# A change to a kernel

A Trainium2 kernel in raw Bass. Each change is traced through the code before it is run; then its result is given, and at the end why.

## The inputs

From the reference program:

~~~python
D_MODEL = 1024
BATCH = 1
SEQ = 256
DEPTH = 1
HEAD_DIM = 64
SCALE = HEAD_DIM ** -0.5
EPS = 1e-6
NEG = -1e30
DIL_PAIRS = ((128, 1), (512, 4), (2048, 16))
N_DIL_GROUPS = len(DIL_PAIRS)
HEADS_A = 8
WIDTH_A = N_DIL_GROUPS * HEADS_A * HEAD_DIM
OUT_A = HEADS_A * HEAD_DIM
ROT_DIM_A = HEAD_DIM // 4
THETA_PARTIAL = 500000.0
HEADS_B_Q = 8
HEADS_B_KV = 2
WIDTH_B_Q = HEADS_B_Q * HEAD_DIM
WIDTH_B_KV = HEADS_B_KV * HEAD_DIM
OUT_B = WIDTH_B_Q
Q_BLOCK = 128
GRID_W = 64
THETA_AXIAL = 10000.0
N_BRANCHES = 2
IN_COLS = 3 * WIDTH_A + WIDTH_B_Q + 2 * WIDTH_B_KV + N_BRANCHES * D_MODEL
N_EXPERTS = 32
TOP_K = 4
D_FF = 1024
SWIGLU_LIMIT = 7.0
SWIGLU_ALPHA = 1.702
EXPERT_BLOCK = 128
DEPTH_2 = 2
N_MIXERS = 3
GDN_DK = 128
GDN_DV = 128
GDN_HEADS = D_MODEL // GDN_DK
GDN_CONV = 4
GDN_CHUNK = 64
GDN_QK = GDN_HEADS * GDN_DK
GDN_V = GDN_HEADS * GDN_DV
GDN_IN = 2 * GDN_QK + 2 * GDN_V + 2 * GDN_HEADS
MOBA_DH = 128
MOBA_HEADS = D_MODEL // MOBA_DH
MOBA_BLOCK = 256
def setup_inputs(seed=0):
    out = dict(first_inputs(seed))
    for name, value in second_inputs(seed + 1).items():
        if name != "x":
            out[name + "_2"] = value
    return out
def setup_inputs(seed=0):
    import zlib
    import numpy as np
    out = dict(_drawn_inputs(seed))
    spreads = {}
    factors = {'qn_a': 3.053,
     'kn_a': 5.092,
     'qn_b': 3.459,
     'b_gate_up': 4.705,
     'b_down': 5.343,
     'a_norm_g_2': 22.807}
    for name, (base, spread) in spreads.items():
        noise = np.random.default_rng([zlib.crc32(name.encode()), seed]).standard_normal(out[name].shape)
        drawn = base * np.exp(spread * noise) if base else spread * noise
        out[name] = jnp.asarray(drawn.astype(out[name].dtype))
    for name, factor in factors.items():
        out[name] = (out[name] * factor).astype(out[name].dtype)
    return out
~~~

## The kernel

This version passes the check below. Parts that the changes do not touch are left out, as marked.

~~~python
from contextlib import ExitStack
import numpy as np
import concourse.bass as bass
from concourse import mybir
F32 = mybir.dt.float32
F32R = mybir.dt.float32r
I32 = mybir.dt.int32
U32 = mybir.dt.uint32
ALU = mybir.AluOpType
ACT = mybir.ActivationFunctionType
AX = mybir.AxisListType.X
P = 128
S = 256
NT = S // P
D = 1024
KD = D // P
HD = 64
HA = 8
NG = 3
NE = 32
FF = 1024
# ... lines 22 to 27 left out
RING = 6
SLOT = 4096
FF2 = 2816
NEG = -1e30
def shape_constants():
    t = np.arange(P)
    ident = np.eye(P)
# ... lines 35 to 64 left out
    levels = []
# ... lines 66 to 73 left out
C_IDENT, C_TRI, C_TRIS, C_COUNT = 0, 128, 256, 384
# ... lines 75 to 87 left out
    def on(self, instruction):
        instruction.then_inc(self.sem, 1)
        self.count += 1
        return self.count
# ... lines 92 to 99 left out
def first_timeline():
    events, step = [], 0
# ... lines 102 to 104 left out
                events.append(("half", c, tile, half))
# ... lines 106 to 118 left out
OUT_LOAD = PROJ_LOAD + 2
PRE_LOADS = OUT_LOAD + 2
# ... lines 121 to 125 left out
FULL_LOADS = 2
# ... lines 127 to 138 left out
H2 = D // HD2
LOAD_QKV, LOAD_Z, LOAD_GDN_OUT = 0, 6, 8
# ... lines 141 to 153 left out
TURN_GDN = 16
TURN_LN1 = [20, 32]
TURN_MOBA_IN, TURN_MOBA_OUT = 24, 28
RAW_SLOTS = (1, 0)
def freed_after(load):
# ... lines 159 to 172 left out
    n, piece = divmod(i - 12, 3)
    if piece < 2:
        return None, 4 * layer + 2 * n + piece + 1
    return G_FFN[layer] + 24 + 2 * n + 2, None
LOAD_SHAPES = [(KD, 512)] * 10
for _layer in range(2):
    LOAD_SHAPES += [(KD, n) for n in FFN_CHUNKS for _ in range(2)]
    LOAD_SHAPES += [(b - a, 512) for _ in range(2) for a, b in W2_PARTS]
# ... lines 181 to 204 stand in the diff
    events, step, turned_heads = [], 0, 0
    for c, (kind, _) in enumerate(MOBA_CHUNKS):
        for tile in range(NT):
            events.append(("half", c, tile, 0))
            done = 2 * c + tile - 1
            if done >= 0 and MOBA_CHUNKS[done // 2][0] != "v":
                events.append(("turn_heads", done // 2, done % 2))
            if c >= 3 and step < 10:
                events.append(("attend", step))
# ... lines 214 to 216 left out
            events.append(("half", c, tile, 1))
# ... lines 218 to 233 left out
def program(nc, t, out):
    ctx = ExitStack()
    with ctx:
# ... lines 237 to 245 left out
        with ExitStack() as moe_scope:
            bias_parts = moe_scope.enter_context(nc.sbuf_tensor("bias_parts", [P, 2, 512], F32R))
            hot = moe_scope.enter_context(nc.sbuf_tensor("hot", [P, P], F32R))
        rows = sb("rows", [P, 2 * D])
# ... lines 250 to 254 left out
        with ExitStack() as first_scope:
            def sb1(name, shape):
                return first_scope.enter_context(nc.sbuf_tensor(name, shape, F32))
            ring = sb1("ring", [P, RING, SLOT])
# ... lines 259 to 270 left out
        ps = ctx.enter_context(nc.psum_tensor("ps", [P, 8, 512], F32))
        def area(at, *shape):
            n = int(np.prod(shape))
            ap = arena[:, at:at + n]
            if len(shape) == 2:
                return ap.rearrange("p (a b) -> p a b", b=shape[1])
            if len(shape) == 3:
                return ap.rearrange("p (a b c) -> p a b c", b=shape[1], c=shape[2])
            return ap
        ident = base[:, C_IDENT:C_IDENT + P]
        tri = base[:, C_TRI:C_TRI + P]
# ... lines 282 to 326 left out
        x_split, act_high_done, pre_cast, pre_split = map(sem, (
# ... lines 328 to 384 left out
        loaded2 = [sem(f"loaded_second{i}") for i in range(len(RAW_SLOTS))]
        split_ready, w2_used, hid_split, mb_inverted = map(
# ... lines 387 to 401 left out
            "moba_copied", "moba_heads", "moba_turned", "moba_in_place", "moba_scores",
            "moba_peak", "moba_probs", "moba_probs_turned", "moba_probsT", "moba_weighted",
            "moba_o"))
        levels = late[:, 0:7 * P].rearrange("p (l n) -> p l n", n=P)
        causal = late[:, 7 * P:9 * P]
# ... lines 407 to 413 stand in the diff
        o_gdn = area(8192, NT, D)
        X, XT, LT = area(10240, 4, 512), area(12288, 4, 512), area(15872, 4, 512)
        act_high, act_low = act_parts[:, 0], act_parts[:, 1]
        conv = area(10240, 2, S)
        unit_sq, unit = area(10752, 512), area(11264, 2, 512)
        decay = area(14336, 2, 512)
        level_ct, left = area(2048, 2, 512), area(3072, 2, 512)
# ... lines 421 to 426 stand in the diff
        ba, nab, lsp = (scratch[:, a:a + 32].rearrange("p (t n) -> p t n", t=NT) for a in (0, 32, 64))
        beta, lg = (scratch[:, a:a + 16].rearrange("p (t n) -> p t n", t=NT) for a in (96, 112))
        cum, e_cum = scratch[:, 128:144], scratch[:, 144:160]
        rest, k_scale = scratch[:, 160:168], scratch[:, 168:176]
# ... lines 431 to 434 left out
        o_ss, o_r = scratch[:, 0:16], scratch[:, 16:32]
# ... lines 436 to 453 left out
        def raw_place(load, k, n):
            return slot(RAW_SLOTS[load % len(RAW_SLOTS)], k, n)
        def part_place(load, part_, k, n):
            return split_w[load % 2][:, part_, 0:k * n].rearrange("p (k n) -> p k n", n=n)
# ... lines 458 to 471 left out
        def _(sync):
# ... lines 473 to 475 left out
            sync.dma_start(ident, t["base"][:, C_IDENT:C_IDENT + P]).then_inc(ident_in, 16)
# ... lines 477 to 494 left out
            def expert_chunk(e, c):
                src = w_gu[e, c] if c < 4 else w_dn[e, c - 4]
                s = slot_of(c)
                sync.dma_start(ring[:, s, :], src).then_inc(loaded[s], 16)
# ... lines 499 to 541 left out
        def _(pool):
# ... lines 543 to 554 left out
            def head_scales(m, n):
                pool.wait_ge(heads_summed, m + 1)
                at = 8 * (m % 2)
# ... lines 558 to 601 left out
        def _(pe):
# ... lines 603 to 628 left out
            def turn(r, tile, src):
                for b in range(2):
                    for j in range(4):
                        k = 4 * b + j
                        mm = pe.transpose(ps[:, 4 + 2 * tile + b, j * P:(j + 1) * P],
                                          src[:, tile, k * P:(k + 1) * P], ident)
                    mm.then_inc(turned, 1)
# ... lines 636 to 821 left out
            with pe.Fori(0, blocks) as b:
# ... lines 823 to 829 left out
                for c in range(4):
# ... lines 831 to 833 left out
                    for j in range(2):
                        for bank in (1, 2):
                            for n, half in enumerate((low, high)):
                                at = (bank - 1) * FF + n * 512
# ... lines 838 to 871 left out
            def split_wait(load, k, kn):
                if k in (0, kn // 2):
                    pe.wait_ge(split_ready, 2 * (load - LOAD_GDN_OUT) + 1 + (k >= kn // 2))
# ... lines 875 to 883 left out
            def tok(tile):
                s_ = slice(tile * P, (tile + 1) * P)
# ... lines 886 to 898 left out
            def four(bank, src):
                for j in range(4):
                    mm = pe.transpose(ps[:, bank, j * P:(j + 1) * P], src(j), ident)
                return mm
            for kind, n in GDN_TIMELINE:
                if kind == "conv":
                    g, load = G_QKV + n, LOAD_QKV + n // 4
                    pe.wait_ge(gemm_free[g % GB], g // GB)
                    pe.wait_ge(loaded2[load % len(RAW_SLOTS)], 16 * (load // len(RAW_SLOTS) + 1))
                    for k in range(KD):
                        at = P * (n % 4)
# ... lines 910 to 912 left out
                elif kind == "z":
                    g, load, tile = G_Z + n, LOAD_Z + n // 2, n % 2
                    pe.wait_ge(gemm_free[g % GB], g // GB)
                    pe.wait_ge(loaded2[load % len(RAW_SLOTS)], 16 * (load // len(RAW_SLOTS) + 1))
# ... lines 917 to 928 left out
                elif kind == "unit_turn":
                    which, half, tile = n // 4, (n // 2) % 2, n % 2
                    pe.wait_ge(silu_done, 8 * which + 4 * half + 4)
                    if n >= 2:
                        pe.wait_ge(un_ready, n - 1)
                    src = (qT, kT)[which]
                    four(4 + n % 2, lambda j: src[:, 4 * half + j, tile * P:(tile + 1) * P])\
                        .then_inc(un_turned, 1)
                elif kind == "unit_back":
                    pe.wait_ge(un_ready, n + 1)
                    if n >= 2:
# ... lines 940 to 982 stand in the diff
                    c = slice(j * P, (j + 1) * P)
                    mm = pe.matmul(ps[:, b, c], level_ct[:, n % 2, c], X[:, group, c], start=True,
                                   stop=True)
                mm.then_inc(iv_t1, 1)
            def both_products(n):
                group, b = n % 4, 4 * (n % 2)
                pe.wait_ge(iv_t1s, n + 1)
                if n >= 2:
                    pe.wait_ge(iv_x, 8 + n - 1)
# ... lines 992 to 998 left out
                mm.then_inc(iv_y, 1)
# ... lines 1000 to 1004 left out
            def batch(bank, lhs, rhs, wait):
                for s_, v_ in wait:
                    pe.wait_ge(s_, v_)
                for j in range(4):
                    c = slice(j * P, (j + 1) * P)
                    mm = pe.matmul(ps[:, bank, c], lhs(c), rhs(c), start=True, stop=True)
                mm.then_inc(fin_pe, 1)
            for half in range(2):
                batch(half, lambda c: XT[:, half, c], lambda c: vb[:, half, c],
                      [(iv_x, 8 + 24)])
            for half in range(2):
                batch(2 + half, lambda c: k_beta[:, half, c], lambda c: XT[:, 2 + half, c], [])
            for half in range(2):
                batch(4 + half, lambda c: XT[:, 2 + half, c], lambda c: vb[:, 2 + half, c], [])
            for half in range(2):
# ... lines 1020 to 1038 stand in the diff
            def feed_forward(layer):
                def turn_hidden(i):
                    j, tile = divmod(i, 2)
                    read_out(pe, G_FFN[layer] + 4 * j + 2 + tile)
                    if layer + i:
                        pe.wait_ge(hid_split, 12 * layer + i)
                    for c in range(FFN_CHUNKS[j] // P):
                        mm = pe.transpose(ps[:, 3, c * P:(c + 1) * P],
                                          hidden[:, i % 2, c * P:(c + 1) * P], ident)
# ... lines 1048 to 1060 left out
                for n in range(2):
                    for piece, (k0, k1) in enumerate(W2_PARTS):
# ... lines 1063 to 1068 left out
                        for tile in range(NT):
# ... lines 1070 to 1072 left out
                            s_ = slice(tile * P, (tile + 1) * P)
# ... lines 1074 to 1087 left out
            for event in MOBA_TIMELINE:
# ... lines 1089 to 1105 left out
                elif event[0] == "turn_heads":
# ... lines 1107 to 1110 left out
                    four(3, lambda j: heads_m[:, m % 2, j * P:(j + 1) * P]).then_inc(mb_turned, 1)
# ... lines 1112 to 1151 left out
        def _(act):
# ... lines 1153 to 1162 left out
            for tile in range(NT):
                for b in range(2):
                    s_ = (slice(None), slice(4 * b, 4 * b + 4), slice(tile * P, (tile + 1) * P))
                    act.wait_ge(turn_done, 2 * tile + b + 1)
                    act.activation(pre_high[s_], xT[s_], ACT.Copy).then_inc(act_high_done, 1)
            def cast_quarter(load, q):
# ... lines 1169 to 1179 left out
                s_ = slice(kn // 4 * q, kn // 4 * q + kn // 4)
# ... lines 1181 to 1184 left out
            for event in TIMELINE:
# ... lines 1186 to 1220 left out
                elif event[0] == "turn_heads":
# ... lines 1222 to 1225 left out
                    if kind == "kv_b":
                        dst, src = kT_b[:, s], ps[:, 3, 0:P]
                    else:
                        src = ps[:, 3, :].rearrange("p (j n) -> p j n", n=P)
# ... lines 1230 to 1233 left out
                elif event[0] == "attend":
# ... lines 1235 to 1238 left out
                    if i < UNITS:
# ... lines 1240 to 1242 left out
                        if i < PAIR_UNITS:
                            for kv in range(2):
                                ins = act.activation(probs[:, kv * S:(kv + 1) * S],
# ... lines 1246 to 1248 left out
                        else:
                            ins = act.activation(probs, probs, ACT.Exp, bias=neg_peak[:, 0:1],
                                                 scale=HD ** -0.5, accum_out=psum_[:, 0:1])
                        ins.then_inc(probs_ready, 1)
            for b in range(2):
                for tile in range(NT):
                    act.wait_ge(o_turned, 2 * b + tile + 1)
                    act.activation(oT_parts[:, 0, b, :, tile * P:(tile + 1) * P],
                                   ps[:, 4 + 2 * b + tile, :].rearrange("p (c s) -> p c s", s=P),
                                   ACT.Copy).then_inc(act_high_done, 1)
# ... lines 1259 to 1271 left out
            act.dma_start(late[:, 0:9 * P], t["late"]).then_inc(late_in, 16)
# ... lines 1273 to 1278 left out
            for tile in range(NT):
                for b in range(2):
                    act.wait_ge(turned, 4 + 2 * tile + b + 1)
                    act.activation(pre_high[:, 4 * b:4 * b + 4, tile * P:(tile + 1) * P],
                                   ps[:, 4 + 2 * tile + b, :].rearrange("p (k n) -> p k n", n=P),
                                   ACT.Copy).then_inc(act_high_done, 1)
# ... lines 1285 to 1305 left out
            with act.Fori(0, blocks) as b:
# ... lines 1307 to 1312 left out
                act.activation(y_e, ps[:, 3, :], ACT.Copy).then_inc(m_y, 1)
            for tile in range(NT):
                for b in range(2):
                    act.wait_ge(turned, TURN_X2 + 2 * tile + b + 1)
                    act.activation(actT[:, 4 * b:4 * b + 4, tile * P:(tile + 1) * P],
                                   ps[:, 4 + 2 * tile + b, :].rearrange("p (k n) -> p k n", n=P),
                                   ACT.Copy).then_inc(turn_done, 1)
# ... lines 1320 to 1325 left out
            for kind, n in GDN_TIMELINE:
                if kind == "conv":
                    read_out(act, G_QKV + n)
                    act.activation((qT, kT, vT)[n // 8][:, n % 8, :], conv[:, n % 2, :], ACT.Silu)\
                        .then_inc(silu_done, 1)
# ... lines 1331 to 1335 left out
                elif kind == "sums":
                    act.wait_ge(gd_cols, 1)
                    step.on(act.activation(e_cum, cum, ACT.Exp))
                    act.activation(k_scale, rest, ACT.Exp).then_inc(gd_decay, 1)
                elif kind == "unit_turn":
                    act.wait_ge(un_turned, n + 1)
                    if n:
                        act.wait_ge(un_summed, n)
                    act.activation(unit_sq, ps[:, 4 + n % 2, :], ACT.Square).then_inc(un_squared, 1)
                elif kind == "unit_back":
                    which, half, tile = n // 4, (n // 2) % 2, n % 2
                    act.wait_ge(un_back, n + 1)
# ... lines 1348 to 1370 stand in the diff
                    act.wait_ge(ln_square, i)
                act.activation(junk, res[:, i % 2, :], ACT.Square, bias=ln_mu[:, i % 2:i % 2 + 1],
                               accum_out=ln_var[:, i % 2:i % 2 + 1]).then_inc(ln_square, 1)
            def ln_load(place, g_name, b_name, layer):
                act.dma_start(ln_rows[place][:, 0, :], everyone(g_name, layer * D, D))\
                    .then_inc(ln_in, 16)
                act.dma_start(ln_rows[place][:, 1, :], everyone(b_name, layer * D, D))\
# ... lines 1378 to 1411 left out
            for event in MOBA_TIMELINE:
                if event[0] == "half" and event[3]:
# ... lines 1414 to 1417 left out
                    if kind == "v":
                        act.activation(v_m[:, tile, half * 512:(half + 1) * 512], ps[:, g % GB, :],
                                       ACT.Copy).then_inc(gemm_free[g % GB], 1)
                    else:
# ... lines 1422 to 1424 left out
                        act.activation(four_heads(heads_m[:, m % 2]), four_heads(ps[:, g % GB, :]),
                                       ACT.Copy).then_inc(mb_copied, 1)
# ... lines 1427 to 1436 left out
                elif event[0] == "attend":
# ... lines 1438 to 1447 left out
                    if 0 <= i - 1 < MOBA_UNITS:
# ... lines 1449 to 1453 left out
                        act.activation(probsT_m[:, 0:n], ps[:, 6, 0:n], ACT.Copy).then_inc(mb_pt, 1)
# ... lines 1455 to 1461 left out
        def _(dve):
            step = Signal(v_step)
            def after(n):
                dve.wait_ge(v_step, n)
            def turn_out(first, tile, gain, into=actT):
                for b in range(2):
                    dve.wait_ge(turned, first + 2 * tile + b + 1)
                    src = ps[:, 4 + 2 * tile + b, :].rearrange("p (k n) -> p k n", n=P)
                    dst = into[:, 4 * b:4 * b + 4, tile * P:(tile + 1) * P]
                    if gain is None:
                        ins = dve.tensor_copy(dst, src)
                    else:
                        ins = dve.tensor_tensor(dst, src, gain[:, 4 * b:4 * b + 4, None]
# ... lines 1475 to 1480 left out
            def split_half(load, half):
                k, n = LOAD_SHAPES[load]
                raw = len(RAW_SLOTS)
                if half == 0:
                    dve.wait_ge(loaded2[load % raw], 16 * (load // raw + 1))
                    if load >= LOAD_GDN_OUT + 2:
                        used_up(dve, load - 2)
                s_ = slice(half * (k // 2), k // 2 if half == 0 else k)
                split(part_place(load, 0, k, n)[:, s_, :], part_place(load, 1, k, n)[:, s_, :],
                      raw_place(load, k, n)[:, s_, :]).then_inc(split_ready, 1)
# ... lines 1491 to 1493 left out
            def turn_split(first, tile):
                for b in range(2):
                    dve.wait_ge(turned, first + 2 * tile + b + 1)
                    s_ = (slice(None), slice(4 * b, 4 * b + 4), slice(tile * P, (tile + 1) * P))
                    split(act_high[s_], act_low[s_],
                          ps[:, 4 + 2 * tile + b, :].rearrange("p (k n) -> p k n", n=P))\
                        .then_inc(turn_done, 1)
# ... lines 1501 to 1508 left out
            def low_quarter(load, q):
                kn, n = LOAD_K[load], LOAD_N[load]
                s_ = slice(kn // 4 * q, kn // 4 * q + kn // 4)
# ... lines 1512 to 1519 left out
            for i, gain in enumerate((qn_a, kn_a)):
                for g in range(NG):
                    at = (i * NG + g) * NT
# ... lines 1523 to 1809 left out
            def choose_weights(n):
# ... lines 1811 to 1817 left out
                for a in range(2):
                    ins = dve.tensor_reduce(weights[:, :, a, :],
                                            matchw.rearrange("p (t k) s -> p t s k", k=TOPK), AX,
                                            ALU.add)
                ins.then_inc(m_dup, 1)
            def next_slots():
                dve.tensor_scalar(slot_at, slot_at, float(-BLK), None, ALU.add).then_inc(m_g, 1)
            def hot_rows(n):
# ... lines 1826 to 1831 left out
                dve.tensor_scalar(bounds, bounds, -1.0, None, ALU.add).then_inc(hot_shifted, 1)
# ... lines 1833 to 1846 left out
            for q in (1, 3):
                low_rows = slice(NE * q, NE * q + NE)
                ins = dve.tensor_tensor(bias_parts[low_rows], raw_bias[low_rows],
                                        bias_parts[low_rows], ALU.subtract)
            ins.then_inc(bias_split, 1)
# ... lines 1852 to 1885 left out
            for tile in range(NT):
                for n in range(2):
                    x = res[:, tile, n * 512:(n + 1) * 512]
                    dve.tensor_tensor(x, ps[:, 4 + 2 * tile + n, :], x, ALU.add).then_inc(m_x2, 1)
# ... lines 1890 to 1892 left out
            for tile in range(NT):
                g = G_BA + tile
                dve.wait_ge(gemm_ready, g + 1)
                dve.tensor_tensor(ba[:, tile, :], ps[:, g % GB, 0:16], dt16, ALU.add)\
# ... lines 1897 to 1900 left out
                                     ALU.min).then_inc(gd_logits, 1)
            dve.wait_ge(gd_soft, 1)
            n = step.on(dve.scalar_tensor_tensor(lg, ba[:, :, 8:16], 0.0, lsp[:, :, 0:8], ALU.max,
                                                 ALU.add))
            after(n)
# ... lines 1906 to 1911 stand in the diff
                    x, y = ps[:, g % GB, 0:S], conv[:, n % 2, :]
                    dve.wait_ge(gemm_ready, g + 1)
                    if n >= 2:
                        dve.wait_ge(silu_done, n - 1)
                    c = step.on(dve.tensor_scalar(y, x, taps[:, 3, n:n + 1], None, ALU.mult))
                    for back in (1, 2, 3):
                        after(c)
                        ins = dve.scalar_tensor_tensor(y[:, back:], x[:, 0:S - back],
# ... lines 1920 to 1923 left out
                    ins.then_inc(gemm_free[g % GB], 1)
                elif kind == "sums":
# ... lines 1926 to 1928 left out
                    dve.tensor_tensor(rest, ps[:, 3, 16:24], cum[:, 0:8], ALU.subtract)\
                        .then_inc(gd_cols, 1)
# ... lines 1931 to 1933 left out
                elif kind == "unit_turn":
# ... lines 1935 to 1937 left out
                    dve.tensor_reduce(r, four_v(unit_sq), AX, ALU.add).then_inc(un_summed, 1)
                    dve.wait_ge(un_scale, n + 1)
                    if n >= 2:
                        dve.wait_ge(un_back, n - 1)
                    dve.scalar_tensor_tensor(four_v(unit[:, n % 2]), four_v(ps[:, 4 + n % 2, :]),
                                             1.0 if which else HD2 ** -0.5,
                                             r[:, :, None].broadcast_to([P, 4, P]), ALU.mult,
                                             ALU.mult).then_inc(un_ready, 1)
                    dve.wait_ge(un_ready, n + 1)
                    if which:
                        by = (k_scale if tile == 0 else bg)[:, 4 * half:4 * half + 4]
                        c = step.on(dve.tensor_tensor(
                            four_v((k_dec if tile == 0 else k_beta)[:, half]), four_v(unit[:, n % 2]),
                            by[:, :, None].broadcast_to([P, 4, P]), ALU.mult))
# ... lines 1952 to 2003 stand in the diff
                if n < 20:
                    step.on(dve.tensor_tensor(X[:, group], X[:, group], ps[:, b + 1, :],
# ... lines 2006 to 2013 stand in the diff
                dve.tensor_copy(U1[:, half], ps[:, 4 + half, :]).then_inc(fin_dve, 1)
            for half in range(2):
                dve.wait_ge(fin_pe, 7 + half)
# ... lines 2017 to 2053 stand in the diff
                part_ = res[:, tile, n * 512:(n + 1) * 512]
                dve.scalar_tensor_tensor(part_, part_, ALPHA, ps[:, g % GB, :], ALU.mult, ALU.add,
                                         accum_out=ln_sum[:, 2 * tile + n:2 * tile + n + 1])\
                    .then_inc(gemm_free[g % GB], 1)
            def layer_norm(i, products, place, meanwhile=None):
# ... lines 2059 to 2066 left out
                dve.tensor_scalar(mu, mu, -1.0 / D, None, ALU.mult).then_inc(ln_mean, 1)
# ... lines 2068 to 2075 left out
                dve.tensor_tensor(x, x, ln_rows[place][:, 1, :], ALU.add).then_inc(ln_done, 1)
# ... lines 2077 to 2084 left out
            def feed_forward(layer, next_load):
                first = LOAD_FFN[layer]
                def hidden_split(i):
                    j, tile = divmod(i, 2)
                    k = FFN_CHUNKS[j] // P
                    s_ = (slice(None), slice(4 * j, 4 * j + k), slice(tile * P, (tile + 1) * P))
                    dve.wait_ge(hid_evac, 12 * layer + i + 1)
                    dve.tensor_tensor(hid_low[s_], ps[:, 3, 0:k * P]
                                      .rearrange("p (j n) -> p j n", n=P), hid_high[s_],
                                      ALU.subtract).then_inc(hid_split, 1)
# ... lines 2095 to 2231 left out
~~~

## The check

Each version is built for the chip and then run in the instruction-level simulator with its race detector on. The run must end, and the outputs must be finite and agree with the reference within bounds. A version can fail by a data race, a semaphore race, a deadlock, NaN or inf, wrong values, a read of memory that it has not written, or a refusal by the build. The simulator fills memory that was never written with NaN and refuses most reads of bytes that still belong to an earlier tile.

## Change 1, to the kernel above

~~~diff
--- before.py
+++ after.py
@@ -181,24 +181,27 @@
     LOAD_SHAPES += [(KD, 512)] * (8 if _layer == 0 else 0)
 def gdn_timeline():
     events = []
-    for m in range(24 + 4 + 6):
-        if m < 24:
-            events.append(("conv", m))
-        elif m < 28:
-            events.append(("z", m - 24))
+    for m in range(24):
+        events.append(("conv", m))
         for n in range(8):
             at = (n // 4) * 8 + ((n // 2) % 2) * 4 + 3 + 2 + n % 2
             if m == at:
                 events.append(("unit_turn", n))
             if m == at + 2:
                 events.append(("unit_back", n))
-        for k in range(4):
-            if m == 16 + (k // 2) * 4 + 3 + 2 + k % 2:
-                events.append(("v_turn", k))
+        if m in (21, 22):
+            events.append(("v_turn", m - 21))
         if m == 2:
             events.append(("sums", 0))
-    return events
+    events += [("pair", 0), ("v_turn", 2), ("z", 0), ("v_turn", 3)]
+    for group in range(1, 4):
+        events += [("pair", group), ("left_turn", group - 1), ("z", group)]
+    return events + [("left_turn", 3)]
 GDN_TIMELINE = gdn_timeline()
+FIRST_XT = [1, 2, 4, 6]
+FIRST_X = [3, 5, 7, 8]
+GDN_SPLITS = {4 + 8 * i + 2 * q: (LOAD_GDN_OUT + i, q) for i in range(2) for q in range(4)}
+PRE_QUARTERS = 4 * (PRE_LOADS - FULL_LOADS)
 MOBA_CHUNKS = [("k", 0), ("q", 0), ("v", 0), ("k", 1), ("q", 1), ("v", 1)]
 MOBA_UNITS = 2 * H2
 def moba_timeline():
@@ -407,7 +410,8 @@
         ba_w = small[:, 64:64 + KD * 16].rearrange("p (k n) -> p k n", n=16)
         a_log, dt_bias, o_gain = gains[:, 544:552], gains[:, 552:560], gains[:, 560:688]
         taps = cols[:, 16:112].rearrange("p (i m) -> p i m", m=24)
-        qT, kT, vT = area(0, H2, S), area(2048, H2, S), area(4096, H2, S)
+        qT, kT = area(0, H2, S), area(2048, H2, S)
+        vT = ring[:, 5, 0:H2 * S].rearrange("p (h n) -> p h n", n=S)
         aT = area(4096, 4, 512)
         vb = area(6144, 4, 512)
         k_dec, k_beta = area(8192, 2, 512), area(9216, 2, 512)
@@ -421,6 +425,7 @@
         U0, w1T = area(2048, 2, 512), area(3072, 2, 512)
         state, U1 = area(10240, 2, 512), area(11264, 2, 512)
         z_rows = rows[:, :].rearrange("p (t n) -> p t n", t=NT)
+        o_gated_rows = area(12288, NT, D)
         junk_o, junk = area(14336, D), area(13312, D)
         ln_rows = [area(15872, 2, D), rows[:, :].rearrange("p (a n) -> p a n", a=2)]
         scratch = small[:, 192:384]
@@ -940,43 +945,45 @@
                         pe.wait_ge(un_evac, n - 1)
                     four(6 + n % 2, lambda j: unit[:, n % 2, j * P:(j + 1) * P]).then_inc(un_back, 1)
                 else:
-                    half, tile = n // 2, n % 2
-                    pe.wait_ge(silu_done, 16 + 4 * half + 4)
-                    pe.wait_ge(un_ready, 8)
-                    if n >= 2:
-                        pe.wait_ge(v_scaled, n - 1)
-                    four(4 + n % 2, lambda j: vT[:, 4 * half + j, tile * P:(tile + 1) * P])\
-                        .then_inc(v_turned, 1)
-            for z in range(4):
+                    if kind == "v_turn":
+                        half, tile = n // 2, n % 2
+                        pe.wait_ge(silu_done, 16 + 4 * half + 4)
+                        if n == 0:
+                            pe.wait_ge(gd_cols, 1)
+                        else:
+                            pe.wait_ge(v_scaled, n)
+                        four(3, lambda j: vT[:, 4 * half + j, tile * P:(tile + 1) * P])\
+                            .then_inc(v_turned, 1)
+                    elif kind == "pair":
+                        tile, half = divmod(n, 2)
+                        s = slice(tile * P, (tile + 1) * P)
+                        if n == 0:
+                            pe.wait_ge(un_evac, 8)
+                        else:
+                            pe.wait_ge(gd_lt, n)
+                        for j in range(4):
+                            h, c = 4 * half + j, slice(j * P, (j + 1) * P)
+                            pe.matmul(ps[:, 4, c], lg[:, tile, h:h + 1].broadcast_to([P, P]), tri,
+                                      start=True, stop=True)
+                            pe.matmul(ps[:, 5, c], beta[:, tile, h:h + 1].broadcast_to([P, P]),
+                                      ident, start=True, stop=True)
+                            pe.matmul(ps[:, 6, c], kT[:, h, s], kT[:, h, s], start=True, stop=True)
+                            mm = pe.matmul(ps[:, 7, c], kT[:, h, s], qT[:, h, s], start=True,
+                                           stop=True)
+                        mm.then_inc(gd_pair, 1)
+                    elif kind == "left_turn":
+                        pe.wait_ge(iv_x, FIRST_XT[n])
+                        if n == 0:
+                            pe.wait_ge(v_scaled, 4)
+                        else:
+                            pe.wait_ge(iv_x, FIRST_X[n - 1])
+                        four(3, lambda j: XT[:, n, j * P:(j + 1) * P]).then_inc(iv_y, 1)
+            for z in range(2, 4):
                 read_out(pe, G_Z + z)
-            pe.wait_ge(un_evac, 8)
-            pe.wait_ge(v_scaled, 4)
-            for group in range(4):
-                tile, half = divmod(group, 2)
-                b = 4 * (group % 2)
-                s = slice(tile * P, (tile + 1) * P)
-                if group >= 2:
-                    pe.wait_ge(gd_lt, group - 1)
-                for j in range(4):
-                    h, c = 4 * half + j, slice(j * P, (j + 1) * P)
-                    pe.matmul(ps[:, b, c], lg[:, tile, h:h + 1].broadcast_to([P, P]), tri, start=True,
-                              stop=True)
-                    pe.matmul(ps[:, b + 1, c], beta[:, tile, h:h + 1].broadcast_to([P, P]), ident,
-                              start=True, stop=True)
-                    pe.matmul(ps[:, b + 2, c], kT[:, h, s], kT[:, h, s], start=True, stop=True)
-                    mm = pe.matmul(ps[:, b + 3, c], kT[:, h, s], qT[:, h, s], start=True, stop=True)
-                mm.then_inc(gd_pair, 1)
-            pe.wait_ge(gd_lt, 4)
-            for group in range(4):
-                b = 4 * (group % 2)
-                pe.wait_ge(iv_x, 2 * group + 1)
-                if group >= 2:
-                    pe.wait_ge(iv_x, 2 * (group - 2) + 2)
-                four(b + 1, lambda j: XT[:, group, j * P:(j + 1) * P]).then_inc(iv_y, 1)
             def left_product(n):
                 group, b = n % 4, 4 * (n % 2)
                 pe.wait_ge(iv_ct, n + 1)
-                pe.wait_ge(iv_x, 8 + max(n - 3, 0))
+                pe.wait_ge(iv_x, 8 + n - 3 if n > 3 else FIRST_X[n])
                 if n >= 2:
                     pe.wait_ge(iv_t1s, n - 1)
                 for j in range(4):
@@ -1020,19 +1027,19 @@
                 batch(6 + half, lambda c: k_dec[:, half, c], lambda c: U0[:, half, c],
                       [(fin_act, half + 1)])
             for half in range(2):
-                batch(half, lambda c: w1T[:, half, c], lambda c: state[:, half, c],
+                batch(half, lambda c: aT[:, half, c], lambda c: U0[:, half, c], [])
+            for half in range(2):
+                batch(2 + half, lambda c: w1T[:, half, c], lambda c: state[:, half, c],
                       [(fin_act, 2 + half + 1), (fin_dve, 3 + half)])
             for half in range(2):
-                batch(2 + half, lambda c: qT[:, 4 * half + c.start // P, P:S], lambda c: state[:, half, c], [])
-            for half in range(2):
-                batch(4 + half, lambda c: aT[:, half, c], lambda c: U0[:, half, c],
-                      [(fin_dve, half + 1)])
+                batch(4 + half, lambda c: qT[:, 4 * half + c.start // P, P:S],
+                      lambda c: state[:, half, c], [(fin_dve, half + 1)])
             for half in range(2):
                 batch(6 + half, lambda c: aT[:, 2 + half, c], lambda c: U1[:, half, c],
-                      [(fin_dve, 4 + half + 1), (fin_dve, 3 + half)])
+                      [(fin_dve, 4 + half + 1)])
             for tile in range(NT):
                 pe.wait_ge(o_gated, tile + 1)
-                turn(4, tile, o_gdn)
+                turn(4, tile, o_gated_rows)
                 pe.wait_ge(turn_done, TURN_GDN + 2 * tile + 2)
                 for n in range(2):
                     second(G_GDN_OUT + 2 * tile + n, tok(tile), LOAD_GDN_OUT + n, KD, 512)
@@ -1348,23 +1355,37 @@
                     act.activation((qT, kT)[which][:, 4 * half:4 * half + 4, tile * P:(tile + 1) * P],
                                    ps[:, 6 + n % 2, :].rearrange("p (j n) -> p j n", n=P), ACT.Copy)\
                         .then_inc(un_evac, 1)
-            for group in range(4):
-                act.wait_ge(gd_diff, group + 1)
-                act.activation(decay[:, group % 2], decay[:, group % 2], ACT.Exp).then_inc(gd_e, 1)
+                elif kind == "pair":
+                    act.wait_ge(gd_diff, n + 1)
+                    act.activation(decay[:, n % 2], decay[:, n % 2], ACT.Exp).then_inc(gd_e, 1)
+            def cast_part(load, q):
+                k, n = LOAD_SHAPES[load]
+                if q == 0:
+                    act.wait_ge(loaded2[load % len(RAW_SLOTS)], 16 * (load // len(RAW_SLOTS) + 1))
+                s_ = slice(k // 4 * q, k // 4 * q + k // 4)
+                act.activation(part_place(load, 0, k, n)[:, s_, :], raw_place(load, k, n)[:, s_, :],
+                               ACT.Copy).then_inc(pre_cast, 1)
             for n in range(24):
                 act.wait_ge(iv_t1, n + 1)
                 if n >= 2:
                     act.wait_ge(iv_y, 4 + n - 1)
                 act.activation(left[:, n % 2], ps[:, 4 * (n % 2), :], ACT.Copy).then_inc(iv_t1s, 1)
+                if n in GDN_SPLITS:
+                    cast_part(*GDN_SPLITS[n])
             for i, dst in enumerate((U0[:, 0], U0[:, 1], w1T[:, 0], w1T[:, 1])):
                 act.wait_ge(fin_pe, i + 1)
                 act.wait_ge(iv_y, 4 + 24)
                 act.activation(dst, ps[:, i, :], ACT.Copy).then_inc(fin_act, 1)
-            for tile in range(NT):
-                act.wait_ge(fin_dve, 8 if tile == 0 else 12)
-                if tile:
-                    act.wait_ge(o_summed, tile)
-                act.activation(junk_o, o_gdn[:, tile, :], ACT.Square).then_inc(o_squared, 1)
+            for half in range(2):
+                act.wait_ge(fin_pe, 9 + half)
+                act.activation(junk_o[:, half * 512:(half + 1) * 512], ps[:, half, :], ACT.Square)\
+                    .then_inc(o_squared, 1)
+            act.wait_ge(o_summed, 1)
+            for half in range(2):
+                act.wait_ge(fin_dve, 9 + half)
+                act.activation(junk_o[:, half * 512:(half + 1) * 512],
+                               o_gdn[:, 1, half * 512:(half + 1) * 512], ACT.Square)\
+                    .then_inc(o_squared, 1)
             def ln_squares(i):
                 act.wait_ge(ln_mean, i + 1)
                 if i % 2:
@@ -1906,6 +1927,39 @@
             dve.scalar_tensor_tensor(lg, lg, -1.0, e_alog[:, None, :].broadcast_to([P, NT, 8]),
                                      ALU.mult, ALU.mult).then_inc(gd_g, 1)
             four_v = lambda ap: ap.rearrange("p (j n) -> p j n", n=P)
+            wide = ident[:, None, :].broadcast_to([P, 4, P])
+            def pair_decay(group):
+                tile, half = divmod(group, 2)
+                e = decay[:, group % 2]
+                dve.wait_ge(gd_pair, group + 1)
+                for j in range(4):
+                    at = 8 * tile + 4 * half + j
+                    ins = dve.tensor_scalar(e[:, j * P:(j + 1) * P], ps[:, 4, j * P:(j + 1) * P],
+                                            cum[:, at:at + 1], 0.0, ALU.subtract, ALU.min)
+                ins.then_inc(gd_diff, 1)
+                if group:
+                    copy_left(group - 1)
+                dve.wait_ge(gd_e, group + 1)
+                c = step.on(dve.tensor_tensor(aT[:, group], ps[:, 7, :], e, ALU.mult))
+                d = step.on(dve.tensor_tensor(LT[:, group], ps[:, 6, :], e, ALU.mult))
+                after(c)
+                step.on(dve.tensor_tensor(four_v(aT[:, group]), four_v(aT[:, group]),
+                                          tri[:, None, :].broadcast_to([P, 4, P]), ALU.mult))
+                after(d)
+                dve.tensor_tensor(LT[:, group], LT[:, group], ps[:, 5, :], ALU.mult)\
+                    .then_inc(gd_lt, 1)
+            def first_left(group):
+                dve.wait_ge(gd_lt, group + 1)
+                c = step.on(dve.tensor_tensor(four_v(XT[:, group]), four_v(LT[:, group]),
+                                              levels[:, 0, None, :].broadcast_to([P, 4, P]), ALU.mult))
+                after(c)
+                dve.tensor_tensor(four_v(XT[:, group]), wide, four_v(XT[:, group]), ALU.subtract)\
+                    .then_inc(iv_x, 1)
+            def copy_left(group):
+                if group == 0:
+                    dve.wait_ge(silu_done, 24)
+                dve.wait_ge(iv_y, group + 1)
+                dve.tensor_copy(X[:, group], ps[:, 3, :]).then_inc(iv_x, 1)
             for kind, n in GDN_TIMELINE:
                 if kind == "conv":
                     g = G_QKV + n
@@ -1952,52 +2006,33 @@
                 elif kind == "v_turn":
                     half, tile = n // 2, n % 2
                     dve.wait_ge(v_turned, n + 1)
-                    dve.tensor_tensor(four_v(vb[:, 2 * tile + half]), four_v(ps[:, 4 + n % 2, :]),
+                    dve.tensor_tensor(four_v(vb[:, 2 * tile + half]), four_v(ps[:, 3, :]),
                                       beta[:, tile, 4 * half:4 * half + 4, None]
                                       .broadcast_to([P, 4, P]), ALU.mult).then_inc(v_scaled, 1)
-            after(c)
+                elif kind == "pair":
+                    pair_decay(n)
+                    if n == 0:
+                        dve.wait_ge(late_in, 16)
+                    first_left(n)
+            copy_left(2)
+            copy_left(3)
             for place in range(len(RAW_SLOTS), RING):
                 dve.wait_ge(used[expert_chunk_in(place)], blocks)
             for z in range(4):
                 read_out(dve, G_Z + z)
-            c = step.on(dve.tensor_tensor(
-                rows[:, :].rearrange("p (h n) -> p h n", n=P),
-                rows[:, :].rearrange("p (h n) -> p h n", n=P),
-                o_gain[:, None, :].broadcast_to([P, 16, P]), ALU.mult))
-            dve.wait_ge(un_back, 8)
-            dve.wait_ge(v_scaled, 4)
-            for group in range(4):
-                tile, half = divmod(group, 2)
-                b = 4 * (group % 2)
-                e = decay[:, group % 2]
-                dve.wait_ge(gd_pair, group + 1)
-                for j in range(4):
-                    at = 8 * tile + 4 * half + j
-                    ins = dve.tensor_scalar(e[:, j * P:(j + 1) * P], ps[:, b, j * P:(j + 1) * P],
-                                            cum[:, at:at + 1], 0.0, ALU.subtract, ALU.min)
-                ins.then_inc(gd_diff, 1)
-                dve.wait_ge(gd_e, group + 1)
-                c = step.on(dve.tensor_tensor(aT[:, group], ps[:, b + 3, :], e, ALU.mult))
-                d = step.on(dve.tensor_tensor(LT[:, group], ps[:, b + 2, :], e, ALU.mult))
-                after(c)
-                c = step.on(dve.tensor_tensor(four_v(aT[:, group]), four_v(aT[:, group]),
-                                              tri[:, None, :].broadcast_to([P, 4, P]), ALU.mult))
-                after(d)
-                dve.tensor_tensor(LT[:, group], LT[:, group], ps[:, b + 1, :], ALU.mult)\
-                    .then_inc(gd_lt, 1)
-            dve.wait_ge(late_in, 16)
-            wide = ident[:, None, :].broadcast_to([P, 4, P])
-            def first_left(group):
-                dve.wait_ge(gd_lt, group + 1)
-                c = step.on(dve.tensor_tensor(four_v(XT[:, group]), four_v(LT[:, group]),
-                                              levels[:, 0, None, :].broadcast_to([P, 4, P]), ALU.mult))
-                after(c)
-                dve.tensor_tensor(four_v(XT[:, group]), wide, four_v(XT[:, group]), ALU.subtract)\
-                    .then_inc(iv_x, 1)
-            for group in range(4):
-                first_left(group)
-                dve.wait_ge(iv_y, group + 1)
-                dve.tensor_copy(X[:, group], ps[:, 4 * (group % 2) + 1, :]).then_inc(iv_x, 1)
+            def gained(tile):
+                z = z_rows[:, tile, :].rearrange("p (h n) -> p h n", n=P)
+                return step.on(dve.tensor_tensor(z, z, o_gain[:, None, :].broadcast_to([P, 8, P]),
+                                                 ALU.mult))
+            def low_part(load, q):
+                k, n = LOAD_SHAPES[load]
+                s_ = slice(k // 4 * q, k // 4 * q + k // 4)
+                dve.wait_ge(pre_cast, PRE_QUARTERS + 4 * (load - LOAD_GDN_OUT) + q + 1)
+                ins = dve.tensor_tensor(part_place(load, 1, k, n)[:, s_, :],
+                                        raw_place(load, k, n)[:, s_, :],
+                                        part_place(load, 0, k, n)[:, s_, :], ALU.subtract)
+                if q % 2:
+                    ins.then_inc(split_ready, 1)
             for n in range(24):
                 group, b = n % 4, 4 * (n % 2)
                 dve.wait_ge(iv_y, 4 + n + 1)
@@ -2006,8 +2041,10 @@
                                               ALU.subtract))
                 dve.tensor_tensor(XT[:, group], XT[:, group], ps[:, b + 2, :], ALU.subtract)\
                     .then_inc(iv_x, 1)
-                if n in (3, 8, 13, 18):
-                    split_half(LOAD_GDN_OUT + n // 10, int(n in (8, 18)))
+                if n in (1, 3):
+                    z_gained = gained(n // 2)
+                if n in GDN_SPLITS:
+                    low_part(*GDN_SPLITS[n])
             dve.wait_ge(iv_y, 4 + 24)
             for half in range(2):
                 dve.wait_ge(fin_pe, 5 + half)
@@ -2017,37 +2054,50 @@
                 dve.tensor_copy(state[:, half], ps[:, 6 + half, :]).then_inc(fin_dve, 1)
             dve.wait_ge(fin_dve, 2)
             for half in range(2):
-                dve.wait_ge(fin_pe, 9 + half)
-                dve.tensor_tensor(U1[:, half], U1[:, half], ps[:, half, :], ALU.subtract)\
+                dve.wait_ge(fin_pe, 11 + half)
+                dve.tensor_tensor(U1[:, half], U1[:, half], ps[:, 2 + half, :], ALU.subtract)\
                     .then_inc(fin_dve, 1)
-            o_half = lambda tile, half: o_gdn[:, tile, half * 512:(half + 1) * 512]
+            row_half = lambda ap, tile, half: ap[:, tile, half * 512:(half + 1) * 512]
+            after(z_gained)
+            def gate(tile):
+                halves = []
+                for half in range(2):
+                    src = ps[:, half, :] if tile == 0 else row_half(o_gdn, 1, half)
+                    if tile == 0:
+                        dve.wait_ge(o_squared, half + 1)
+                    halves.append(step.on(dve.tensor_tensor(
+                        row_half(o_gated_rows, tile, half), src, row_half(z_rows, tile, half),
+                        ALU.mult)))
+                return halves[1]
+            def head_sums(tile):
+                dve.wait_ge(o_squared, 2 * tile + 2)
+                dve.tensor_reduce(o_ss[:, 8 * tile:8 * tile + 8],
+                                  junk_o.rearrange("p (h n) -> p h n", n=P), AX, ALU.add)\
+                    .then_inc(o_summed, 1)
+            def scaled_heads(tile, gated):
+                dve.wait_ge(o_scale, tile + 1)
+                after(gated)
+                o3 = o_gated_rows[:, tile, :].rearrange("p (h n) -> p h n", n=P)
+                dve.tensor_tensor(o3, o3, o_ss[:, 8 * tile:8 * tile + 8, None]
+                                  .broadcast_to([P, 8, P]), ALU.mult).then_inc(o_gated, 1)
+            head_sums(0)
+            gated = gate(0)
             for half in range(2):
                 dve.wait_ge(fin_pe, 13 + half)
-                dve.tensor_copy(o_half(0, half), ps[:, 4 + half, :]).then_inc(fin_dve, 1)
-            for half in range(2):
-                dve.wait_ge(fin_pe, 11 + half)
-                dve.tensor_tensor(four_v(o_half(1, half)), four_v(ps[:, 2 + half, :]),
+                dve.tensor_tensor(four_v(row_half(o_gdn, 1, half)), four_v(ps[:, 4 + half, :]),
                                   e_cum[:, 8 + 4 * half:12 + 4 * half, None].broadcast_to([P, 4, P]),
                                   ALU.mult).then_inc(fin_dve, 1)
+            scaled_heads(0, gated)
             for half in range(2):
-                dve.wait_ge(fin_dve, 9 + half)
+                dve.wait_ge(fin_dve, 7 + half)
                 dve.wait_ge(fin_pe, 15 + half)
-                dve.tensor_tensor(o_half(1, half), o_half(1, half), ps[:, 6 + half, :], ALU.add)\
-                    .then_inc(fin_dve, 1)
-            eight = lambda ap: ap.rearrange("p (h n) -> p h n", n=P)
-            for tile in range(NT):
-                dve.wait_ge(o_squared, tile + 1)
-                dve.tensor_reduce(o_ss[:, 8 * tile:8 * tile + 8], eight(junk_o), AX, ALU.add)\
-                    .then_inc(o_summed, 1)
-                if tile:
-                    turn_split(TURN_GDN, 0)
-                dve.wait_ge(o_scale, tile + 1)
-                o3 = eight(o_gdn[:, tile, :])
-                c = step.on(dve.tensor_tensor(o3, o3, o_ss[:, 8 * tile:8 * tile + 8, None]
-                                              .broadcast_to([P, 8, P]), ALU.mult))
-                after(c)
-                dve.tensor_tensor(o_gdn[:, tile, :], o_gdn[:, tile, :], z_rows[:, tile, :], ALU.mult)\
-                    .then_inc(o_gated, 1)
+                dve.tensor_tensor(row_half(o_gdn, 1, half), row_half(o_gdn, 1, half),
+                                  ps[:, 6 + half, :], ALU.add).then_inc(fin_dve, 1)
+            dve.wait_ge(fin_dve, 10)
+            gated = gate(1)
+            head_sums(1)
+            turn_split(TURN_GDN, 0)
+            scaled_heads(1, gated)
             turn_split(TURN_GDN, 1)
             def ln_add(tile, n, g):
                 dve.wait_ge(gemm_ready, g + 1)
~~~

### Trace

1. The hunks, in order.
   - Timeline: `gdn_timeline` now interleaves `conv`, `unit_*` and `v_turn`, then `pair`, `z` and `left_turn`. New tables are `FIRST_XT = [1, 2, 4, 6]`, `FIRST_X = [3, 5, 7, 8]`, `GDN_SPLITS` and `PRE_QUARTERS`.
   - `vT` moves from arena 4096..6144 to `ring[:, 5, 0:2048]`.
   - New name `o_gated_rows` = arena 12288..14336.
   - PE timeline: `v_turn` moves to bank 3; `pair` uses banks 4 to 7; `left_turn` uses bank 3 and `iv_y`; `left_product` gets a new `iv_x` threshold.
   - PE tail: the batches are reordered over banks 0 to 7, `turn` reads `o_gated_rows`.
   - ACT: `pair` exponentials, `cast_part` with `pre_cast`, squares per half.
   - DVE: `pair_decay`, `first_left`, `copy_left` defined ahead of the timeline, their calls, `gained`, `low_part`, new output tail (`fin_dve`, `o_squared`, `o_summed`, `o_gated`).

2. Timeline by hand. `unit_turn` falls at m = 5, 6, 9, 10, 13, 14, 17, 18 and `unit_back` two later, last at 20. `v_turn` 0 and 1 fall at 21 and 22. The tail is pair 0, v_turn 2, z 0, v_turn 3, pair 1, left_turn 0, z 1, pair 2, left_turn 1, z 2, pair 3, left_turn 2, z 3, left_turn 3. `v_turn` 0 waits `silu_done` 20, reachable after conv 19; `v_turn` 2 waits 24, reachable after conv 23. No cycle here.

3. Does the move of `vT` collide with expert weights in slot 5? ACT writes `vT` after `gemm_ready` of conv 16 and later, which PE issues after its expert loop. The Trainium skill's TensorE page says MATMULs start and complete in program order, so the expert reads of slot 5 are over. If a split half lives in slot 5, `low_part` starts at n = 4, and DVE has passed `v_turned` 4 by then. The definition of `split_w` is left out. The printed order closes this question.

4. Banks 4 to 7 in `pair`. For n = 0, `pe.wait_ge(un_evac, 8)` covers ACT's reads of 6 and 7; PE's own wait on `un_ready` 8 in the last `unit_back` covers 4 and 5. For n >= 1, `pe.wait_ge(gd_lt, n)` follows DVE's last read of bank 5, with `after(c)` and `after(d)` ahead of it for 7 and 6, and `gd_e` ahead of them for 4. Closed.

5. Bank 3 for values. `v_turn` 0 waits `gd_cols` 1, later ones wait `v_scaled` n, and `left_turn` 0 waits `v_scaled` 4. The vb read is finished before each overwrite. Closed.

6. Do `X` copies trample `conv`, `unit_sq` or `unit` (arena 10240..12288)? `X[:, 0]` is `conv`, and `copy_left(0)` waits `silu_done` 24. `X[:, 1]` is `unit_sq`, last written by ACT before `un_squared` 8 and reduced by DVE. `X[:, 2:4]` is `unit`, last read on PE by `unit_back` 7, which precedes every `left_turn` on PE, and on DVE in `unit_turn` 7, ahead of the `after(c)` in pair 0. Closed.

7. Count `iv_x` on DVE. `pair_decay` holds `if group:` / `copy_left(group - 1)`, followed in the event by `first_left(n)`.
   - pair 0: `first_left(0)` gives 1.
   - pair 1: `copy_left(0)` gives 2, `first_left(1)` gives 3.
   - pair 2: `copy_left(1)` gives 4, `first_left(2)` gives 5.
   - pair 3: `copy_left(2)` gives 6, `first_left(3)` gives 7.
   - after the loop: `copy_left(2)` gives 8, `copy_left(3)` gives 9.
   
   The tables say XT at 1, 2, 4, 6 and X at 3, 5, 7, 8, a total of 8. The code makes nine increments, and group 2 is copied twice. The tables fit an order in which pair g copies group g - 2.

8. Does the mismatch deadlock? `left_turn` 0 waits `iv_x` 1: met; `iv_y` becomes 1 and releases `copy_left(0)`. `left_turn` 1 waits 2 and `FIRST_X[0]` = 3: met after `first_left(1)`, and at 3 `X[:, 0]` is copied and `XT[:, 1]` written. `left_turn` 2 waits 4 and 5: met after `first_left(2)`. `left_turn` 3 waits 6 and 7: met after `first_left(3)`. The `pair` waits on `gd_lt` n are met in turn, and DVE's `gd_e` waits need only ACT after `gd_diff`. No hang, and the first three copies read the right data.

9. What orders the second `copy_left(2)`? Its wait is `dve.wait_ge(iv_y, 3)`, already passed in pair 3. It then runs `dve.tensor_copy(X[:, 2], ps[:, 3, :])`. On PE, `left_turn` 3 has waited only for `iv_x` 7, which `first_left(3)` gives just before, and writes `four(3, ...)` to the same bank 3. PE does not wait for 8, and DVE does not wait for `iv_y` 4. Read and write of one bank, all quadrants, are unordered in both directions. The PSUM page of the Trainium skill states that a TensorE write and a VectorE read in one bank and quadrant at once is a collision.

10. What follows from the ninth increment? `left_product(2)` waits `FIRST_X[2]` = 7 and reads `X[:, 2]`, which the second copy may still write, though `left_product(1)` and the z waits come first. `left_product(3)` waits 8, which is the repeated copy of group 2, so `X[:, 3]` may not be written. In the loop `8 + n - 3` is one short for n = 4 onward, and `both_products` waits are one update short too. If the repeated copy reads late, `X[:, 2]` holds group 3's transpose.

11. Gemm banks: `for z in range(2, 4)` waits the last two z evacuations; z 1 is earlier on ACT, a strict FIFO by the Trainium skill. `left_product(0)` into bank 0 is covered.

12. Tail. `fin_pe`: 9 and 10 are `aT` x `U0` in banks 0 and 1, 11 and 12 `w1T` x `state` in 2 and 3, 13 and 14 `qT` in 4 and 5, 15 and 16 in 6 and 7. DVE and ACT waits match. `fin_dve` runs 1..6, then 7, 8 for scaled halves, 9, 10 for sums, matching `7 + half` and `9 + half`. Bank 0 and 1: ACT squares, then DVE `gate(0)` waits `o_squared` half + 1, after `head_sums(0)`. `junk` overlaps `o_gated_rows` tile 1, but `turn_split(TURN_GDN, 1)` precedes any `ln_mean`. Closed.

13. Weighing. The first fault met is step 9: the repeated `copy_left(2)` reads bank 3 with no order against PE's `left_turn` 3, on every schedule. Wrong values from step 10 come later, and no earlier hang or unwritten read was found. The forecast is a data race on PSUM bank 3 between PE and DVE.

Verdict before the run: it fails with a data race (chance of passing: 3 in 100).

### Result

The version failed with a data race.

~~~text
PsumBankConflict: PSUM bank conflict (core 0): PE WRITE(ps) and the earlier DVE READ(ps) both use PSUM bank 3, partitions 0-31, and nothing orders them: the earlier instruction is DVE instruction #1123 and engine PE is only synchronized with DVE instructions through #1122.
Prior Instruction I-8550 : DVE TensorCopy wait:S[inverse_products]>=3 out=[dt.float32@arena_set+11264:[[17920, 128], [1, 512]]] in=[dt.float32@ps_set+1536:[[4096, 128], [1, 512]]]  update:S[inverse_updated]++1
Current Instruction I-2943 :  PE Matmult wait:S[inverse_updated]>=7 out=[dt.float32@ps_set+1536:[[4096, 128], [1, 128]]] in=[dt.float32@base_set:[[1440, 128], [1, 128]], dt.float32@arena_set+13824:[[17920, 128], [1, 128]]] start_tensor_calc=True stop_tensor_calc=True is_transpose=True tile_size=(128, 128) tile_position=(0, 0) 
~~~

## Trying a fix

Steps 7 and 9 found this. I-8550, waiting `inverse_products` 3, is the repeated `copy_left(2)`; I-2943, waiting `inverse_updated` 7, is `left_turn` 3 on bank 3. Value 7 must mean group 2's sole copy: `pair_decay` needs distance two.

~~~diff
--- before.py
+++ after.py
@@ -1938,6 +1938,6 @@
                                             cum[:, at:at + 1], 0.0, ALU.subtract, ALU.min)
                 ins.then_inc(gd_diff, 1)
-                if group:
-                    copy_left(group - 1)
+                if group >= 2:
+                    copy_left(group - 2)
                 dve.wait_ge(gd_e, group + 1)
                 c = step.on(dve.tensor_tensor(aT[:, group], ps[:, 7, :], e, ALU.mult))
~~~

Copies 0 and 1 now run in pairs 2 and 3, copies 2 and 3 after the loop, so `iv_x` runs XT 1, 2, 4, 6 and X 3, 5, 7, 8 as the tables say. `left_turn` n waits for copy n - 1, and every copy follows its own turn without a cycle. The total is 8 again. The remaining risk is a later fault in the rewritten tail or in left-out waits, which seems small. Chance of passing: 89 in 100.

The patched version passed the check.

The run bears out the recount: the eight increments of `first_left` and `copy_left` fit the thresholds of `left_turn` and `left_product`, and the check ends clean; the patched version was not run on a chip. The patch cures the fault, with copies 0 and 1 one pair later. "must mean" and "needs distance two" are too strong: deleting the `copy_left(2)` after the loop instead puts that copy at 6, before `first_left(3)` at 7, and by count every threshold still holds.

## Why change 1 failed

The rule comes from the Trainium skill's PSUM page: a TensorE write and a VectorE read of one bank and quadrant must be kept apart by a semaphore. Before the change each group was copied once, from bank `b + 1`, and the next `four` into that bank waited `iv_x` for `2 * (group - 2) + 2`, that bank's last copy.

A run on a chip could go wrong: by the PSUM page an overlap raises `PSUM_COLLISION` and readers mostly get wrong data.

The trace in hindsight. The forecast was right, and by the reported cause. Steps 7 and 9 decided it and hold. Step 3 rests on the left-out `split_w` and names only `low_part`, though ACT's `cast_part` writes the split first. Step 11 says `left_product(0)` "is covered" while `GB` is not printed.

Step 10's second fault, `left_product` thresholds one increment early because of the extra copy, was not reported by the failing run. By count the patched version lacks it: eight first increments fit `8 + n - 3` and `FIRST_X`. The failing run supports step 8 as far as `left_turn` 3; the passing run supports step 12 only as far as the simulator checks.

To carry over. When copies move into a software-pipelined loop and a shared counter's thresholds sit in tables, list every increment in issue order. Check that each group is copied once, and that the next writer of the PSUM bank waits for its last reader.
